# A change to a kernel

A Trainium2 kernel in Tile. Each change is traced through the code before it is run; then its result is given, and at the end why.

## The inputs

From the reference program:

~~~python
D_MODEL = 1024
BATCH = 1
SEQ = 256
DEPTH = 2
F32 = jnp.float32
GRID_W = 64
CTX_LEN = 256
EPS = 1e-6
LRU_WIDTH = D_MODEL // 2
LRU_BLOCKS = 8
LRU_BLOCK = LRU_WIDTH // LRU_BLOCKS
LRU_C = 8.0
CONV_W = 4
CONV_PAD = (2, 1)
GLA_HEADS = 4
GLA_DK = 64
GLA_DV = 128
GLA_KEY = GLA_HEADS * GLA_DK
GLA_VAL = GLA_HEADS * GLA_DV
GLA_RANK = 16
GLA_TAU = 16.0
GLA_CHUNK = 64
MIX_WIDTH = LRU_WIDTH + GLA_VAL
EVEN_SPLITS = (LRU_WIDTH, LRU_WIDTH, GLA_KEY, GLA_KEY, GLA_VAL, GLA_VAL, GLA_RANK, GLA_RANK)
EVEN_IN = sum(EVEN_SPLITS)
ATT_HEADS = 8
KV_HEADS = 2
Q_PER_KV = ATT_HEADS // KV_HEADS
HEAD_DIM = 128
ROPE_THETA = 10000.0
Q_BLOCK = 128
QKV_SPLITS = (ATT_HEADS * HEAD_DIM, KV_HEADS * HEAD_DIM, KV_HEADS * HEAD_DIM)
QKV_WIDTH = sum(QKV_SPLITS)
N_GROUPS = 4
EXPERTS_PER_GROUP = 4
N_EXPERTS = N_GROUPS * EXPERTS_PER_GROUP
EXPERT_HIDDEN = 512
TOP_K = 2
kernel_name = "hybrid_rglru_gla_gqa_hmoe_dit"
~~~

The reference program's inputs, by name, type and shape:

~~~text
x: float32 [1, 256, 1024]
c: float32 [1, 1024]
ctx: float32 [1, 256, 1024]
c_ctx: float32 [1024]
norm1: float32 [2, 1024]
norm2: float32 [2, 1024]
w_ada: float32 [2, 1024, 6144]
b_ada: float32 [2, 6144]
ev_w_in: float32 [1, 1024, 2592]
ev_conv_w: float32 [1, 4, 512]
ev_conv_b: float32 [1, 512]
ev_lru_wa: float32 [1, 2, 8, 64, 64]
ev_lru_ba: float32 [1, 2, 512]
ev_lru_wi: float32 [1, 2, 8, 64, 64]
ev_lru_bi: float32 [1, 2, 512]
ev_lru_lam: float32 [1, 2, 512]
ev_gla_wg: float32 [1, 2, 16, 256]
ev_gla_bg: float32 [1, 2, 256]
ev_gla_norm: float32 [1, 128]
ev_w_out: float32 [1, 1024, 1024]
od_w_qkv: float32 [1, 1024, 1536]
od_q_norm: float32 [1, 128]
od_k_norm: float32 [1, 128]
od_w_o: float32 [1, 1024, 1024]
moe_wg: float32 [2, 1024, 4]
moe_bg: float32 [2, 4]
moe_we: float32 [2, 1024, 16]
moe_be: float32 [2, 16]
moe_w1: float32 [2, 16, 1024, 512]
moe_w3: float32 [2, 16, 1024, 512]
moe_w2: float32 [2, 16, 512, 1024]
~~~

## The kernel

This version passes the check below. Parts that the changes do not touch are left out, as marked.

~~~python
from contextlib import ExitStack
import numpy as np
import concourse.bass as bass
import concourse.tile as tile
from concourse import mybir
from concourse._compat import with_exitstack
from concourse.masks import make_identity
F32 = mybir.dt.float32
F32R = mybir.dt.float32r
BF16 = mybir.dt.bfloat16
I32 = mybir.dt.int32
AF = mybir.ActivationFunctionType
ALU = mybir.AluOpType
AX = mybir.AxisListType
PSUM = bass.MemoryType.PSUM
DRAM = bass.MemoryType.DRAM
P = 128
D = 1024
KD = D // P
NTOK = 512
EPS = 1e-6
NE = 16
FAR = 16384.0
HEADS = 4
CH = 64
GELU_C = 0.7978845608028654
ADA_PER = 2
ADA_GAP = 8
N_TMP0 = 6
N_WIDE = 8
N_TMP1 = 21
N_ACC = 4
N_RAW = 4
N_SPLIT = 4
@with_exitstack
def backbone(ctx, tc, I, out, dbg=None):
    nc = tc.nc
    act, dve, pool, pe, sp = nc.scalar, nc.vector, nc.gpsimd, nc.tensor, nc.sync
    const = ctx.enter_context(tc.tile_pool(name="const", bufs=1))
    rt = ctx.enter_context(tc.tile_pool(name="rt", bufs=1))
    raw_p = ctx.enter_context(tc.tile_pool(name="raw", bufs=N_RAW))
    split_p = ctx.enter_context(tc.tile_pool(name="split", bufs=N_SPLIT))
    acc_p = ctx.enter_context(tc.tile_pool(name="acc", bufs=N_ACC, space=PSUM))
    aux_p = ctx.enter_context(tc.tile_pool(name="aux", bufs=3, space=PSUM))
    ada_p = ctx.enter_context(tc.tile_pool(name="ada", bufs=1, space=PSUM))
    dram = ctx.enter_context(tc.tile_pool(name="dram", bufs=1, space=DRAM))
    def D_(name, ap):
        if dbg is not None:
            dbg(name, ap)
    def acc():
        return acc_p.tile([P, 512], F32, tag="acc", name="acc")
    def aux():
        return aux_p.tile([P, 512], F32, tag="aux", name="aux")
    order, where = [], {}
    slots = [(raw_p, "raw")] * N_RAW
    def plan(key, src):
        where[key] = len(order)
        order.append((key, src))
    def plan_unit(name, w, b):
        for h in range(2):
            plan((name, b, h), w[b, :, h * 2048:(h + 1) * 2048])
    def ada_src(l, j, k):
        return I["w_ada"][l].rearrange("(p k) n -> p k n", k=KD)[:, k, j * 2048:(j + 1) * 2048]
    loaded = {}
    state = {"next": 0, "turn": 0}
    def feed(key):
        i = where[key]
        while state["next"] < min(len(order), i + len(slots)):
            k, src = order[state["next"]]
            pl, tag = slots[state["turn"] % len(slots)]
            r = pl.tile([P, 2048], F32, tag=tag, name="raw")
            sp.dma_start(r, src)
            loaded[k] = r
            state["next"] += 1
            state["turn"] += 1
        return loaded.pop(key)
    ada_left = [(l, j, k) for l in range(2) for j in range(3) for k in range(KD)]
    for _ in range(KD):
        plan(("ada", *ada_left[0]), ada_src(*ada_left.pop(0)))
    a_plan = []
    for n, b in enumerate((0, 1, 2, 3, 4)):
        for h in range(2):
            plan(("w_in", b, h), I["w_in"][b, :, h * 2048:(h + 1) * 2048])
# ... lines 84 to 88 left out
    def plan_ada(n):
        for a in ada_left[:n]:
            plan(("ada", *a), ada_src(*a))
        del ada_left[:n]
    plan_ada(ADA_GAP)
    def w13(n, l, e, h):
        w = I[("w1", "w3")[n]][l, e].rearrange("(p k) n -> p (k n)", k=KD)
        plan((n, l, e, h), w[:, h * 2048:(h + 1) * 2048])
    def w2_(l, e, h):
        w = I["w2"][l, e].rearrange("(p k) n -> p (k n)", k=4)
        plan((2, l, e, h), w[:, h * 2048:(h + 1) * 2048])
# ... lines 100 to 120 left out
    ident = const.tile([P, P], F32, name="ident")
    make_identity(nc, ident)
    cv = const.tile([P, KD, 2], F32, name="cv")
    sp.dma_start(cv, I["cvec"])
    n1c = const.tile([P, 2, KD], F32, name="n1c")
    sp.dma_start(n1c, I["n1c"])
    mod = [const.tile([P, 512], F32, name=f"mod{l}") for l in range(2)]
    for l in range(2):
        sp.dma_start(mod[l], I["bada"][l])
    cT = const.tile([P, KD, 42], F32, name="cT")
    pool.memset(cT, 0.0)
    ce = const.tile([P, KD, 2], F32, name="ce")
# ... lines 133 to 136 left out
    half_neg = const.tile([P, 16], F32, name="half_neg")
    pool.memset(half_neg, -0.5)
    def rsqrt(dst, ssum, n, scale):
        v = const.tile([P, n], F32, tag="rs_v", name="rs_v", bufs=3)
        dve.tensor_scalar(v, ssum, scale, EPS, op0=ALU.mult, op1=ALU.add)
        rsqrt_of(dst, v, n)
    def rsqrt_of(dst, v, n):
        t = const.tile([P, n], F32, tag="rs_t", name="rs_t", bufs=3)
        pool.tensor_tensor(dst, v, half_neg[:, 0:n], op=ALU.pow)
        dve.tensor_tensor(t, dst, dst, op=ALU.mult)
        dve.scalar_tensor_tensor(t, t, -0.5, v, op0=ALU.mult, op1=ALU.mult)
        dve.scalar_tensor_tensor(dst, t, 1.5, dst, op0=ALU.add, op1=ALU.mult)
    ada_ps = {}
    def ada_step(l, j, k):
        if k == 0:
            ada_ps["ps"] = ada_p.tile([P, 512], F32, tag="ada", name="ada")
        ps, b = ada_ps["ps"], 3 * l + j
        r = feed(("ada", l, j, k))
        for c in range(4):
            pe.matmul(ps[32 * c:32 * c + 32, :], cT[:, k, 10 - 2 * b:42 - 2 * b], r[:, c * 512:(c + 1) * 512],
                      start=(k == 0), stop=(k == KD - 1))
        if k == KD - 1:
            dve.tensor_tensor(mod[l], ps, mod[l], op=ALU.add)
    ada_todo = [(l, j, k) for l in range(2) for j in range(3) for k in range(KD)]
    def ada_go(n):
        for _ in range(min(n, len(ada_todo))):
            ada_step(*ada_todo.pop(0))
    def ada_cols(l):
        ps = aux()
        for q in range(4):
            pe.transpose(ps[:, q * P:(q + 1) * P], mod[l][:, q * P:(q + 1) * P], ident)
        v = ps.rearrange("p (q c r) -> p q c r", q=4, c=4)
        r0 = 6 * l
        A1 = const.tile([P, KD, 2], F32, name=f"A1{l}")
        B1 = const.tile([P, KD, 2], F32, name=f"B1{l}")
# ... lines 172 to 176 left out
        return A1, B1
    def rows(alloc, i, b, m, c, row_alloc=None):
        t = alloc("modc")
        pool.dma_start(t.rearrange("(c r) n -> c r n", r=32)[c:c + 2, 0, :],
                       m.rearrange("(c r) n -> c r n", r=32)[c:c + 2, 2 * b + i, :])
        out_ = []
        for h in range(2):
            r = (row_alloc or alloc)("row")
            pool.partition_broadcast(r, t[32 * (c + h):32 * (c + h) + 1, :])
            out_.append(r)
        return out_
    def carve(wide):
        left = []
        def take(name):
            if not left:
                w = wide(name)
                left.extend(w[:, m, :] for m in range(4))
            return left.pop(0)
        return take
    def scale2(alloc, l):
        n2 = alloc("n2")
        sp.dma_start(n2, I["n2rows"][l])
        dve.scalar_tensor_tensor(n2, mod[l], 1.0, n2, op0=ALU.add, op1=ALU.mult)
        return n2
    def split(src, on_act=True):
        hi = split_p.tile([P, 1024], F32R, tag="hi", name="whi")
        lo = split_p.tile([P, 1024], F32R, tag="lo", name="wlo")
        with tc.high_priority():
            if on_act:
                act.activation(hi, src, AF.Copy)
            else:
                dve.tensor_copy(hi, src)
            dve.tensor_tensor(lo, src, hi.bitcast(F32), op=ALU.subtract)
        return hi, lo
    def mm3(ps, a, b, first, last):
        pe.matmul(ps, a[0], b[0], start=first, stop=False)
        pe.matmul(ps, a[0], b[1], start=False, stop=False)
        pe.matmul(ps, a[1], b[0], start=False, stop=last)
    def unit_cols(name, b, hT, done, tokens_still, tiles=range(4), halves=(0, 1), after=None, on_act=True,
                  by_tile=False):
        hh, hl = hT
        pss = {m: acc() for m in tiles}
        for n, h in enumerate(halves):
            raw = feed((name, b, h))
            if by_tile and n == 1:
                parts = [split(raw[:, q * 1024:(q + 1) * 1024], on_act) for q in range(2)]
                for m in tiles:
                    for q, (wh, wl) in enumerate(parts):
                        for kk in range(2):
                            k = 4 * h + 2 * q + kk
                            tok = slice(m * P, (m + 1) * P)
                            w = [x[:, kk * 512:(kk + 1) * 512] for x in (wh, wl)]
                            mm3(pss[m], (hh[:, k, tok], hl[:, k, tok]), w, False, q + kk == 2)
                    done(m, pss[m])
                continue
            for q in range(2):
                wh, wl = split(raw[:, q * 1024:(q + 1) * 1024], on_act)
                for m in tiles:
                    for kk in range(2):
                        k = 4 * h + 2 * q + kk
                        first, last = n + q + kk == 0, n + q + kk == 3
                        tok = slice(m * P, (m + 1) * P)
                        if tokens_still:
                            w = [x[:, kk * 512:(kk + 1) * 512] for x in (wh, wl)]
                            mm3(pss[m], (hh[:, k, tok], hl[:, k, tok]), w, first, last)
                        else:
                            w = [x[:, kk * 512 + m * P:kk * 512 + (m + 1) * P] for x in (wh, wl)]
                            mm3(pss[m], w, (hh[:, k, :], hl[:, k, :]), first, last)
                    if n + q == 2:
                        done(m, pss[m])
            if after:
                after()
    xres = const.tile([P, 4, D], F32, name="xres")
    def norm_T(l, hp, wide):
        ss = const.tile([P, 4], F32, name=f"ss1{l}")
        rs = const.tile([P, 4], F32, name=f"rs1{l}")
        hhi = hp.tile([P, KD, NTOK], F32R, tag="hhi", name="hhi")
        hlo = hp.tile([P, KD, NTOK], F32R, tag="hlo", name="hlo")
        for t in range(4):
            jk = split_p.tile([P, D], F32R, tag="hi", name="jk")
            act.activation(jk, xres[:, t, :], AF.Square, accum_out=ss[:, t:t + 1])
            rsqrt(rs[:, t:t + 1], ss[:, t:t + 1], 1, 1.0 / D)
        xn = []
        for t in range(4):
            x = xres[:, t, :] if l == 0 else hp.tile([P, D], F32, tag="x4", name=f"xn{t}", bufs=4)
            dve.tensor_scalar(x, xres[:, t, :], rs[:, t:t + 1], None, op0=ALU.mult)
            xn.append(x)
        xts = []
# ... lines 265 to 273 left out
        if l == 0:
            ada_go(KD)
        A1, B1 = ada_cols(l)
        for k, xt in enumerate(xts):
            for i, sl in ((1, slice(0, 256)), (0, slice(256, 512))):
                dve.tensor_scalar(xt[:, sl], xt[:, sl], A1[:, k, i:i + 1], B1[:, k, i:i + 1],
                                  op0=ALU.mult, op1=ALU.add)
# ... lines 281 to 283 left out
    rwt = rt.tile([P, 2, KD, 20], F32, name="rwt")
    rbt = rt.tile([P, 2, 20], F32, name="rbt")
    pri = rt.tile([P, 4], F32, name="pri")
    tri = rt.tile([P, 2, P], BF16, name="tri")
    iota = rt.tile([P, P], F32, name="iota")
    tid = rt.tile([P, 4], F32, name="tid")
    def load_router():
        sp.dma_start(rwt, I["rw"])
        sp.dma_start(rbt, I["rb"])
        sp.dma_start(pri, I["pri"])
        sp.dma_start(iota, I["iota"])
        sp.dma_start(tid, I["tid"])
        pool.memset(tri, 1.0)
        pool.affine_select(tri[:, 0, :], tri[:, 0, :], pattern=[[1, P]], compare_op=ALU.is_gt, fill=0.0,
                           base=0, channel_multiplier=-1)
    h2d = {l: dram.tile([(4, 2)[l] * P, D], F32, name=f"h2d{l}") for l in range(2)}
    yd = {l: dram.tile([2 * (4, 2)[l] * P, D], F32, name=f"yd{l}") for l in range(2)}
    class Route:
        pass
    ssq = rt.tile([P, 4, 2], F32, name="ssq")
    def square(t, n):
        jk = split_p.tile([P, D], F32R, tag="hi", name="jk")
        act.activation(jk[:, 0:512], xres[:, t, n * 512:(n + 1) * 512], AF.Square, accum_out=ssq[:, t, n:n + 1])
        if n == 0:
            dve.tensor_scalar(ssq[:, t, 0:1], ssq[:, t, 0:1], 1.0 / D, EPS, op0=ALU.mult, op1=ALU.add)
        else:
            dve.scalar_tensor_tensor(ssq[:, t, 1:2], ssq[:, t, 1:2], 1.0 / D, ssq[:, t, 0:1],
                                     op0=ALU.mult, op1=ALU.add)
    def mod2(l, wide, tmp, streams):
        n2 = scale2(tmp, l)
        A2, B2 = {}, {}
        cut = carve(wide)
        for i in streams:
            A2[i] = rows(tmp, i, 3 * l + 2, n2, 0, cut)
        for i in streams:
            B2[i] = rows(tmp, i, 3 * l + 1, mod[l], 2, cut)
        return A2, B2
    def route(l, NT, tmp, stream, h2_of, AB):
        R = Route()
        t0 = 4 - NT
        A2, B2 = AB
        pl = ada_p.tile([P, 512], F32, tag="ada", name="pl") if l else acc()
        R.h2 = {}
        def tile_(t):
            i = stream(t)
            x = xres[:, t0 + t, :]
            rs = rt.tile([P, 1], F32, tag=f"r2{t}", name="r2")
            rsqrt_of(rs, ssq[:, t0 + t, 1:2], 1)
            h2 = R.h2[t] = h2_of(t)
            hv = h2.rearrange("q (k p) -> q p k", k=KD)
            for n in range(2):
                a = tmp("xa2")
                dve.scalar_tensor_tensor(a, x[:, n * 512:(n + 1) * 512], rs, A2[i][n], op0=ALU.mult, op1=ALU.mult)
                dve.tensor_tensor(hv[:, n * 64:(n + 1) * 64, :], a.rearrange("q (p k) -> q p k", k=KD),
                                  B2[i][n].rearrange("q (p k) -> q p k", k=KD), op=ALU.add)
            if l == 0:
                sp.dma_start(h2d[l][t * P:(t + 1) * P, :], h2)
            for hf in range(2):
                ps = aux()
                for kk in range(4):
                    k = 4 * hf + kk
                    pe.transpose(ps[:, kk * P:(kk + 1) * P], h2[:, k * P:(k + 1) * P], ident)
                hT = tmp("h2T")
                act.activation(hT, ps, AF.Copy)
                for kk in range(4):
                    pe.matmul(pl[:, t * 20:(t + 1) * 20], hT[:, kk * P:(kk + 1) * P], rwt[:, l, 4 * hf + kk, :],
                              start=(hf + kk == 0), stop=(4 * hf + kk == 7))
        R.tile = tile_
        R.finish = lambda: route_end(R, l, NT, pl)
        return R
    def route_end(R, l, NT, pl):
        NTK = NT * P
        def st(name, *shape):
            return rt.tile([P, NT, *shape], F32, tag=name, name=name)
        lg = st("lg", 20)
        dve.tensor_tensor(lg, pl[:, 0:NT * 20].rearrange("p (t e) -> p t e", t=NT),
                          rbt[:, l:l + 1, :].to_broadcast([P, NT, 20]), op=ALU.add)
        pri3 = pri.unsqueeze(1).to_broadcast([P, NT, 4])
        def bc(a, n=4):
            return a.to_broadcast([P, NT, n])
        def first_max(x, nm):
            m, eq, km, oh = st(nm + "m", 1), st(nm + "e", 4), st(nm + "k", 1), st(nm + "o", 4)
            dve.tensor_reduce(m, x, axis=AX.X, op=ALU.max)
            dve.tensor_tensor(eq, x, bc(m), op=ALU.is_equal)
            dve.tensor_tensor(eq, eq, pri3, op=ALU.mult)
            dve.tensor_reduce(km, eq, axis=AX.X, op=ALU.max)
            dve.tensor_tensor(oh, pri3, bc(km), op=ALU.is_equal)
            return m, oh
# ... lines 372 to 383 left out
        M = [st(f"M{k}", 4, 4) for k in range(2)]
# ... lines 385 to 388 left out
        M = [m.rearrange("p t g e -> p t (g e)") for m in M]
        Mb = rt.tile([P, NT, NE], BF16, tag="Mb", name="Mb")
# ... lines 391 to 407 left out
        cnt = rt.tile([P, 1], F32, tag="cnt", name="cnt")
        R.cnt = rt.tile([P, 1], I32, tag="cnti", name="cnti")
        dve.tensor_reduce(cnt, pp[:, 64:64 + NE], axis=AX.X, op=ALU.max)
        dve.tensor_copy(R.cnt, cnt)
        def prepare():
            tp_ = st("tp_", NE)
            R.pk = [st(f"pk{k}", 1) for k in range(2)]
            R.vals = []
            for k in range(2):
                dve.tensor_tensor(tp_, M[k], pos, op=ALU.mult)
                dve.tensor_reduce(R.pk[k], tp_, axis=AX.X, op=ALU.add)
                v = rt.tile([P, NT, 3, NE], F32, tag=f"vals{k}", name=f"vals{k}")
                row = rt.tile([P, NT], F32, tag=f"dst{k}", name=f"dst{k}")
                dve.tensor_scalar(row, tid[:, 0:NT], float(k * NTK), None, op0=ALU.add)
                for n, s in enumerate((tid[:, 0:NT], row, wq[k].rearrange("p t o -> p (t o)"))):
                    dve.tensor_tensor(v[:, :, n, :], M[k], s.unsqueeze(2).to_broadcast([P, NT, NE]), op=ALU.mult)
                R.vals.append(v)
        def tables(base, nm):
            ps = aux()
            for n in range(2 * NT):
                t, k = n // 2, n % 2
                oh = rt.tile([P, P], F32, tag="oh", name="oh", bufs=2)
                dve.tensor_scalar(oh, iota, float(base), R.pk[k][:, t, :], op0=ALU.add, op1=ALU.is_equal)
                pe.matmul(ps[:, 0:48], oh, R.vals[k][:, t].rearrange("p a e -> p (a e)"),
                          start=(n == 0), stop=(n == 2 * NT - 1))
            w = rt.tile([P, NE], F32, tag=nm + "w", name=nm + "w")
            ix = rt.tile([P, 2 * NE], I32, tag=nm + "i", name=nm + "i")
            far = rt.tile([P, 2 * NE], F32, tag=nm + "f", name=nm + "f")
            dve.tensor_scalar(far, ps[:, 0:32], 0.0, FAR, op0=ALU.is_equal, op1=ALU.mult)
            dve.scalar_tensor_tensor(far, ps[:, 0:32], -1.0, far, op0=ALU.add, op1=ALU.add)
            dve.tensor_copy(ix, far)
            dve.tensor_copy(w, ps[:, 32:48])
            return ix, w
        R.M, R.pos, R.wq, R.prepare, R.tables = M, pos, wq, prepare, tables
        return R
    def gather(l, dst, idx):
        n = h2d[l].shape[0]
        pool.indirect_dma_start(out=dst, out_offset=None, in_=h2d[l],
                                in_offset=bass.IndirectOffsetOnAxis(ap=idx, axis=0),
                                bounds_check=n - 1, oob_is_err=False)
    def scatter(l, idx, src):
        n = yd[l].shape[0]
        pool.indirect_dma_start(out=yd[l], out_offset=bass.IndirectOffsetOnAxis(ap=idx, axis=0),
                                in_=src, in_offset=None, bounds_check=n - 1, oob_is_err=False)
    def spare(l, wk, d4, e, jx, jw):
        ci = wk.tile([P, 2], I32, tag="ci", name="ci")
        cw = wk.tile([P, 1], F32, tag="cw", name="cw")
        dve.tensor_copy(ci[:, 0:1], jx[:, bass.ds(e, 1)])
        dve.tensor_copy(ci[:, 1:2], jx[:, bass.ds(e + NE, 1)])
        dve.tensor_copy(cw, jw[:, bass.ds(e, 1)])
        xg = d4("xgv")
        pool.memset(xg, 0.0)
        gather(l, xg, ci[:, 0:1])
        xT = d4("xTv")
        for hf in range(2):
            ps = aux()
            for kk in range(4):
                k = 4 * hf + kk
                pe.transpose(ps[:, kk * P:(kk + 1) * P], xg[:, k * P:(k + 1) * P], ident)
            act.activation(xT[:, hf * 512:(hf + 1) * 512], ps, AF.Copy)
        he = wk.tile([P, 4, P], F32, tag="he", name="hev")
        for m in range(4):
            ps = aux()
            for n, w in enumerate((I["w1"], I["w3"])):
                wt = d4("wv")
                src = w[l, bass.ds(e, 1)].rearrange("o (p k) n -> (o p) k n", k=KD)
                sp.dma_start(wt.rearrange("p (k n) -> p k n", k=KD), src[:, :, m * P:(m + 1) * P])
                for k in range(KD):
                    pe.matmul(ps[:, n * P:(n + 1) * P], xT[:, k * P:(k + 1) * P], wt[:, k * P:(k + 1) * P],
                              start=(k == 0), stop=(k == KD - 1))
            sl = wk.tile([P, 512], F32, tag="sl", name="slv")
            act.activation(sl[:, 0:P], ps[:, 0:P], AF.Silu)
            dve.tensor_tensor(he[:, m, :], sl[:, 0:P], ps[:, P:2 * P], op=ALU.mult)
        ps = aux()
        for k in range(4):
            pe.transpose(ps[:, k * P:(k + 1) * P], he[:, k, :], ident)
        hT = wk.tile([P, 512], F32, tag="sl", name="hTv")
        act.activation(hT, ps, AF.Copy)
        y = d4("yv")
        for m in range(4):
            wt = d4("wv")
            src = I["w2"][l, bass.ds(e, 1)].rearrange("o (k p) n -> (o p) k n", p=P)
            sp.dma_start(wt.rearrange("p (k n) -> p k n", k=4), src[:, :, m * 256:(m + 1) * 256])
            ps = aux()
            for k in range(4):
                pe.matmul(ps[:, 0:256], hT[:, k * P:(k + 1) * P], wt[:, k * 256:(k + 1) * 256],
                          start=(k == 0), stop=(k == 3))
            act.activation(y[:, m * 256:(m + 1) * 256], ps[:, 0:256], AF.Copy, scale=cw)
        scatter(l, ci[:, 1:2], y)
    for t in range(4):
        src = I["ctx"] if t < 2 else I["x"]
        sp.dma_start(xres[:, t, :], src[(t % 2) * P:(t % 2 + 1) * P, :])
    pa = ExitStack()
    hp = pa.enter_context(tc.tile_pool(name="hp", bufs=1))
    tp = pa.enter_context(tc.tile_pool(name="tp", bufs=N_TMP0))
    wp = pa.enter_context(tc.tile_pool(name="wp", bufs=N_WIDE))
    def tmp(name="t"):
        return tp.tile([P, 512], F32, tag="t", name=name)
    def wide(name="w"):
        return wp.tile([P, 2072], F32, tag="w", name=name)[:, 0:2048].rearrange("p (m n) -> p m n", m=4)
    hT = norm_T(0, hp, wide)
    pcol = const.tile([P, 4, 12], F32, name="pcol")
# ... lines 510 to 512 left out
    hb = const.tile([P, 4, 4], F32, name="hb")
    dve.tensor_scalar(hb, pcol[:, :, 5:9], 0.5, None, op0=ALU.mult)
    lam = pcol[:, :, 9:11]
    sp4, nsp4, e_, w_, w2s, s_ = (const.tile([P, 4, 2], F32, name=f"lam{n}") for n in range(6))
# ... lines 517 to 531 left out
    xa = wp.tile([P, 4, 518], F32, tag="w", name="xa")
# ... lines 533 to 535 left out
    def take_xa(m, ps):
        v = xa[:, m, :].rearrange("p (s n) -> p s n", s=2)
        act.activation(v[:, :, 2:258], ps.rearrange("p (s n) -> p s n", s=2), AF.Copy)
        u3 = u[:, m, :].rearrange("p (s n) -> p s n", s=2)
        dve.tensor_scalar(u3, v[:, :, 0:256], pcol[:, m, 0:1], pcol[:, m, 4:5], op0=ALU.mult, op1=ALU.add)
        for j in range(1, 4):
            dve.scalar_tensor_tensor(u3, v[:, :, j:j + 256], pcol[:, m, j:j + 1], u3,
                                     op0=ALU.mult, op1=ALU.add)
# ... lines 544 to 573 left out
    gbc = const.tile([P, 2, 2], F32, name="gbc")
    sp.dma_start(gbc, I["gbc"])
    gnb = const.tile([P, P], F32, name="gnb")
    sp.dma_start(gnb, I["gnb"])
    msk = const.tile([P, 2, P], I32, name="msk")
    sp.dma_start(msk, I["gmask"])
    wlr = hp.tile([P, KD, 32], F32, name="wlr")
# ... lines 581 to 585 left out
    def take_qk(m, ps):
        with tc.high_priority():
            act.activation(qk[:, m, :], ps, AF.Copy)
# ... lines 589 to 591 left out
    for kk in range(2):
# ... lines 593 to 620 left out
    dec = const.tile([P, 4, 8], F32, name="dec")
    for d in range(2):
        dd = slice(2 * d, 2 * d + 2)
        g4 = g[:, dd, :].rearrange("p n (c i) -> p (n c) i", i=CH)
        last = g4[:, :, CH - 1:CH] if d == 0 else g4[:, :, 0:1]
# ... lines 626 to 635 left out
    def take_v(m, ps):
        with tc.high_priority():
            act.activation(vt[:, m, :], ps, AF.Copy)
    unit_cols("w_in", 2, hT, take_v, True, after=lambda: ada_go(ADA_PER))
    kdT = wide("kdT")
    for n in range(4):
# ... lines 642 to 645 left out
    S = {}
    for d in range(2):
        seq = list(range(8)) if d == 0 else [3, 2, 1, 0, 7, 6, 5, 4]
        for ct in range(2):
            n4 = 2 * d + ct
            dsb = [aux(), aux()]
            for c in seq[:-1]:
                pr, t = c % 2, c // 2
                row = slice(pr * CH, (pr + 1) * CH)
                for hp_ in range(2):
                    h = 2 * ct + hp_
                    pe.matmul(dsb[pr][hp_ * CH:(hp_ + 1) * CH, t * P:(t + 1) * P],
                              kdT[row, n4, t * P + hp_ * CH:t * P + (hp_ + 1) * CH],
                              vt[row, t, h * P:(h + 1) * P], start=True, stop=True)
            st = xres[:, n4, :].rearrange("p (c e) -> p c e", c=8)
            for n, c in enumerate(seq[:-1]):
                nx = seq[n + 1]
                ds = dsb[c % 2][:, (c // 2) * P:(c // 2 + 1) * P]
# ... lines 664 to 670 left out
    def take_r(m, ps):
        th = sg[:, m, :]
        act.activation(th, ps, AF.Tanh, scale=0.5)
        dve.scalar_tensor_tensor(th, th, 1.0, ps, op0=ALU.add, op1=ALU.mult)
        th3 = th.rearrange("p (h e) -> p h e", h=4)
        dve.scalar_tensor_tensor(th3, th3, 0.5, gnb.unsqueeze(1).to_broadcast([P, 4, P]),
                                 op0=ALU.mult, op1=ALU.mult)
    unit_cols("w_in", 3, hT, take_r, True, after=lambda: ada_go(ADA_PER))
    oss = const.tile([P, 16], F32, name="oss")
    ors = const.tile([P, 16], F32, name="ors")
    ob = wide("ob")
    for tpr in range(2):
        for pr in range(2):
            row = slice(pr * CH, (pr + 1) * CH)
            at = {}
            for d in range(2):
# ... lines 687 to 689 left out
                for ti in range(2):
                    tok = slice((2 * tpr + ti) * P, (2 * tpr + ti + 1) * P)
                    for ct in range(2):
                        pe.matmul(ps[:, (2 * ti + ct) * P:(2 * ti + ct + 1) * P],
                                  kg[row, 2 * d + ct, tok], qg[row, 2 * d + ct, tok], start=True, stop=True)
                dve.copy_predicated(a.rearrange("p (n i) -> p n i", n=4),
                                    msk[:, d:d + 1, :].to_broadcast([P, 4, P]),
# ... lines 697 to 699 left out
            for ti in range(2):
                t = 2 * tpr + ti
                for ct in range(2):
                    h = 2 * ct + pr
                    reg = slice((2 * ti + ct) * P, (2 * ti + ct + 1) * P)
                    ops = [(ps[:, reg], at[d][:, reg], vt[:, t, h * P:(h + 1) * P], False) for d in range(2)]
                    for cp in range(2):
                        c = 2 * t + cp
                        dirs = [d for d in range(2) if c != (0, 3)[d]]
                        for d in dirs:
                            ops.append((ps[cp * CH:(cp + 1) * CH, reg], qg[row, 2 * d + ct, c * CH:(c + 1) * CH],
                                        S[d, ct][row, c, :], d == dirs[-1]))
                    for n, (o, l, r, last) in enumerate(ops):
                        pe.matmul(o, l, r, start=(n == 0), stop=last)
            o, jk = ob[:, 2 * tpr + pr, :], tmp("jk")
            act.activation(o, ps, AF.Copy)
            for ti in range(2):
                for ct in range(2):
                    reg = slice((2 * ti + ct) * P, (2 * ti + ct + 1) * P)
                    n = (2 * tpr + ti) * 4 + 2 * ct + pr
                    act.activation(jk[:, 0:P], o[:, reg], AF.Square, accum_out=oss[:, n:n + 1])
    rsqrt(ors, oss, 16, 1.0 / P)
    mhi = hp.tile([P, KD, NTOK], F32R, tag="hhi", name="mhi")
    mlo = hp.tile([P, KD, NTOK], F32R, tag="hlo", name="mlo")
    yb = sg
    for t in range(4):
        for h in range(4):
            n = 4 * t + h
            ct, pr = h // 2, h % 2
            reg = slice((2 * (t % 2) + ct) * P, (2 * (t % 2) + ct + 1) * P)
            hs_ = slice(h * P, (h + 1) * P)
            dve.scalar_tensor_tensor(yb[:, t, hs_], ob[:, 2 * (t // 2) + pr, reg], ors[:, n:n + 1],
                                     sg[:, t, hs_], op0=ALU.mult, op1=ALU.mult)
    ya = hsum[0]
    def take_ga(m, ps):
        x2, x3 = tmp("ga2"), tmp("ga3")
        act.activation(x2, ps, AF.Square)
        dve.tensor_scalar(x2, x2, 0.044715, 1.0, op0=ALU.mult, op1=ALU.add)
        dve.tensor_tensor(x3, x2, ps, op=ALU.mult)
        act.activation(x3, x3, AF.Tanh, scale=GELU_C)
        dve.scalar_tensor_tensor(x3, x3, 1.0, ps, op0=ALU.add, op1=ALU.mult)
        dve.scalar_tensor_tensor(ya[:, m, :], x3, 0.5, ya[:, m, :], op0=ALU.mult, op1=ALU.mult)
    unit_cols("w_in", 4, hT, take_ga, False, after=lambda: ada_go(ADA_PER))
    for b in range(4):
        ps = aux()
# ... lines 745 to 752 left out
    for t in range(4):
        src = I["ctx"] if t < 2 else I["x"]
        pool.dma_start(xres[:, t, :], src[(t % 2) * P:(t % 2 + 1) * P, :])
    cut = carve(wide)
    g1 = [rows(tmp, i, 1, mod[0], 0, cut) for i in range(2)]
    AB = mod2(0, wide, tmp, (0, 1))
    h2x = {}
    def h2_of(t):
        if t % 2 == 0:
            h2x[t // 2] = wide("h2x").rearrange("p m n -> p (m n)").rearrange("p (t d) -> p t d", t=2)
        return h2x[t // 2][:, t % 2, :]
    for n in range(2):
        if n == 1:
            R = route(0, 4, tmp, lambda t: int(t < 2), h2_of, AB)
        def add_res(t, ps, n=n):
            y = tmp("y")
            sl = slice(n * 512, (n + 1) * 512)
            dve.tensor_tensor(y, ps, g1[int(t < 2)][n], op=ALU.mult)
            dve.tensor_tensor(xres[:, t, sl], xres[:, t, sl], y, op=ALU.add)
            square(t, n)
            if n == 1:
                R.tile(t)
                ada_go(ADA_GAP // 4)
        unit_cols("w_out", n, (mhi, mlo), add_res, True, halves=(1, 0), by_tile=(n == 1))
    for t in range(4):
        D_(f"x1{t}", xres[:, t, :])
    R.finish()
    pa.close()
    pm = ExitStack()
    wk = pm.enter_context(tc.tile_pool(name="wk", bufs=2))
    def d4(name):
        return wk.tile([P, D], F32, tag="d4", name=name, bufs=5)
    R.prepare()
    ix, wgt = R.tables(0, "t0")
    rv = nc.values_load(R.cnt[0:1, 0:1], min_val=0, max_val=NTOK)
    with tc.If(rv > P):
        for base in range(P, NTOK, P):
            jx, jw = R.tables(base, "tv")
            with tc.For_i(0, NE, 1) as e:
                spare(0, wk, d4, e, jx, jw)
    xs, hs = {}, {}
    def prep_x(e):
        xg = d4("xg")
        if e < 5:
            pool.memset(xg, 0.0)
        gather(0, xg, ix[:, e:e + 1])
        xh = wk.tile([P, KD, P], F32R, tag="xh", name="xh")
        xl = wk.tile([P, KD, P], F32R, tag="xl", name="xl")
        for hf in range(2):
            ps = aux()
            for kk in range(4):
                k = 4 * hf + kk
                pe.transpose(ps[:, kk * P:(kk + 1) * P], xg[:, k * P:(k + 1) * P], ident)
            a, b = (x[:, 4 * hf:4 * hf + 4, :].rearrange("p k n -> p (k n)") for x in (xh, xl))
            act.activation(a, ps, AF.Copy)
            dve.tensor_tensor(b, ps, a.bitcast(F32), op=ALU.subtract)
        xs[e] = xh, xl
    def hidden(e, n, h):
        if h == 0:
            hs[e, n] = acc()
        raw = feed((n, 0, e, h))
        xh, xl = xs[e]
        for q in range(2):
            wh, wl = split(raw[:, q * 1024:(q + 1) * 1024])
            for kk in range(2):
                k = 4 * h + 2 * q + kk
                mm3(hs[e, n], (xh[:, k, :], xl[:, k, :]), [x[:, kk * 512:(kk + 1) * 512] for x in (wh, wl)],
                    k == 0, k == KD - 1)
    prep_x(0)
    prep_x(1)
    hidden(0, 0, 0)
    for e in range(NE):
        hidden(e, 0, 1)
        sl = wk.tile([P, 512], F32, tag="sl", name="sl")
        act.activation(sl, hs[e, 0], AF.Silu)
        hidden(e, 1, 0)
        hidden(e, 1, 1)
        he = wk.tile([P, 4, P], F32, tag="he", name="he")
        dve.tensor_tensor(he.rearrange("q k p -> q p k"), sl.rearrange("q (p k) -> q p k", k=4),
                          hs[e, 1].rearrange("q (p k) -> q p k", k=4), op=ALU.mult)
        ps = aux()
        for k in range(4):
            pe.transpose(ps[:, k * P:(k + 1) * P], he[:, k, :], ident)
        hh = wk.tile([P, 512], F32R, tag="hh", name="hh")
        hl = wk.tile([P, 512], F32R, tag="hl", name="hl")
        act.activation(hh, ps, AF.Copy)
        dve.tensor_tensor(hl, ps, hh.bitcast(F32), op=ALU.subtract)
        if e + 1 < NE:
            hidden(e + 1, 0, 0)
        py = [acc(), acc()]
        for h in range(2):
            raw = feed((2, 0, e, h))
            for q in range(2):
                wh, wl = split(raw[:, q * 1024:(q + 1) * 1024])
                k = 2 * h + q
                ks = slice(k * P, (k + 1) * P)
                for n in range(2):
                    ws = slice(n * 512, (n + 1) * 512)
                    mm3(py[n], (hh[:, ks], hl[:, ks]), (wh[:, ws], wl[:, ws]), k == 0, k == 3)
        if e + 2 < NE:
            prep_x(e + 2)
        y = d4("y")
        for n in range(2):
            act.activation(y[:, n * 512:(n + 1) * 512], py[n], AF.Copy, scale=wgt[:, e:e + 1])
        scatter(0, ix[:, NE + e:NE + e + 1], y)
    def rowt(name):
        return wk.tile([P, 512], F32, tag="g2", name=name, bufs=5)
    g2 = [rows(rowt, i, 2, mod[0], 2) for i in range(2)]
    def add_moe(l, d4, t, NT, g2):
        ya, yb = d4("ya"), d4("yb")
        for k, y in ((0, ya), (1, yb)):
            act.dma_start(y, yd[l][(k * NT + t) * P:(k * NT + t + 1) * P, :])
        dve.tensor_tensor(ya, ya, yb, op=ALU.add)
        for n in range(2):
            sl = slice(n * 512, (n + 1) * 512)
            x = xres[:, 4 - NT + t, sl]
            dve.tensor_tensor(ya[:, sl], ya[:, sl], g2[n], op=ALU.mult)
            dve.tensor_tensor(x, x, ya[:, sl], op=ALU.add)
    for t in range(4):
        add_moe(0, d4, t, 4, g2[int(t < 2)])
    pm.close()
    for t in range(4):
        D_(f"x2{t}", xres[:, t, :])
    pb = ExitStack()
    hp1 = pb.enter_context(tc.tile_pool(name="hp1", bufs=1))
    tp1 = pb.enter_context(tc.tile_pool(name="tp1", bufs=N_TMP1))
    def tmp1(name="t"):
        return tp1.tile([P, 512], F32, tag="t", name=name)
    def wide1(name):
        return hp1.tile([P, 4, 512], F32, tag="xw", name=name, bufs=2)
    rope = hp1.tile([P, 2, 2, 64], F32, name="rope")
    pool.dma_start(rope, I["rope"])
    qkn = hp1.tile([P, 2, P], F32, name="qkn")
    pool.dma_start(qkn, I["qkn"])
    hT = norm_T(1, hp1, wide1)
    def heads(raw, w, n, t):
        hs_ = hp1.tile([P, n], F32, tag="hs", name="hs", bufs=4)
        rs = hp1.tile([P, n], F32, tag="hr", name="hr", bufs=4)
        jk = hp1.tile([P, P], F32, tag="jk", name="jk", bufs=2)
        y = tmp1("hy")
        for h in range(n):
            act.activation(jk, raw[:, h * P:(h + 1) * P], AF.Square, accum_out=hs_[:, h:h + 1])
        rsqrt(rs, hs_, n, 1.0 / P)
        for h in range(n):
            sl = slice(h * P, (h + 1) * P)
            dve.scalar_tensor_tensor(y[:, sl].rearrange("p (two j) -> p j two", two=2),
                                     raw[:, sl].rearrange("p (j two) -> p j two", two=2), rs[:, h:h + 1],
                                     qkn[:, w, :].rearrange("p (j two) -> p j two", two=2),
                                     op0=ALU.mult, op1=ALU.mult)
# ... lines 902 to 916 left out
    def take_kv(t, ps):
        r = tmp1("kv")
        act.activation(r, ps, AF.Copy)
        vv[t] = r[:, 256:512]
        z = heads(r, 1, 2, t)
        pt = aux()
        for g in range(2):
            pe.transpose(pt[:, g * P:(g + 1) * P], z[:, g * P:(g + 1) * P], ident)
        for g in range(2):
            act.activation(kT[g][:, t * P:(t + 1) * P], pt[:, g * P:(g + 1) * P], AF.Copy)
    unit_cols("w_qkv", 2, hT, take_kv, True)
    qT = {}
    def take_q(b):
        def f(t, ps):
            r = tmp1("q")
            act.activation(r, ps, AF.Copy)
            z = heads(r, 0, 4, t)
            pt = aux()
            for h in range(4):
                pe.transpose(pt[:, h * P:(h + 1) * P], z[:, h * P:(h + 1) * P], ident)
            qT[b, t] = tmp1("qT")
            act.activation(qT[b, t], pt, AF.Copy)
        return f
    for b in range(2):
        unit_cols("w_qkv", b, hT, take_q(b), True, (2, 3))
    ohi = hp1.tile([P, KD, 256], F32R, tag="hhi", name="ohi")
    olo = hp1.tile([P, KD, 256], F32R, tag="hlo", name="olo")
    SC = float(P) ** -0.5
    for h in range(8):
        b, g = h // 4, h // 4
        pT = {}
        for t in (2, 3):
            ps = acc()
            pe.matmul(ps, qT[b, t][:, (h % 4) * P:(h % 4 + 1) * P], kT[g], start=True, stop=True)
            mx = hp1.tile([P, 1], F32, tag="mx", name="mx", bufs=4)
            sm = hp1.tile([P, 1], F32, tag="sm", name="sm", bufs=4)
            dve.tensor_reduce(mx, ps, axis=AX.X, op=ALU.max)
            dve.tensor_scalar(mx, mx, -SC, None, op0=ALU.mult)
            p = tmp1("p")
            act.activation(p, ps, AF.Exp, scale=SC, bias=mx, accum_out=sm)
            dve.reciprocal(sm, sm)
            dve.tensor_scalar(p, p, sm, None, op0=ALU.mult)
# ... lines 959 to 971 left out
        dve.tensor_tensor(olo[:, h, :], po[:, 0:256], ohi[:, h, :].bitcast(F32), op=ALU.subtract)
    ada_go(100)
    g1 = rows(tmp1, 0, 4, mod[1], 0)
    AB = mod2(1, wide1, tmp1, (0,))
    for n in range(2):
        if n == 1:
            R = route(1, 2, tmp1, lambda t: 0, lambda t: xres[:, t, :], AB)
        def add_res1(t, ps, n=n):
            y = tmp1("y")
            x = xres[:, 2 + t, n * 512:(n + 1) * 512]
            dve.tensor_tensor(y, ps, g1[n], op=ALU.mult)
            dve.tensor_tensor(x, x, y, op=ALU.add)
            square(2 + t, n)
            if n == 1:
                R.tile(t)
        unit_cols("w_o", n, (ohi, olo), add_res1, True, (0, 1), by_tile=(n == 1))
    R.finish()
    pb.close()
    pm = ExitStack()
    wk = pm.enter_context(tc.tile_pool(name="wk1", bufs=2))
    HC = P // 2
    def d4b(name):
        return wk.tile([P, D], F32, tag="d4", name=name, bufs=5)
    def rowt1(name):
        return wk.tile([P, 512], F32, tag="g2", name=name, bufs=3)
    g2 = rows(rowt1, 0, 5, mod[1], 2)
    rv = nc.values_load(R.cnt[0:1, 0:1], min_val=0, max_val=2 * P)
    with tc.If(rv > HC):
        z = d4b("z")
        pool.memset(z, 0.0)
        for t in range(4):
            pool.dma_start(yd[1][t * P:(t + 1) * P, :], z)
        for t in range(2):
            pool.dma_start(h2d[1][t * P:(t + 1) * P, :], R.h2[t])
        R.prepare()
        for base in range(HC, 2 * P, P):
            jx, jw = R.tables(base, "tv")
            with tc.For_i(0, NE, 1) as e:
                spare(1, wk, d4b, e, jx, jw)
        for t in range(2):
            add_moe(1, d4b, t, 2, g2)
    mt = rt.tile([P, 2, NE], F32, name="mt")
    pm_ = rt.tile([P, 2, NE], F32, name="pm_")
    wt = rt.tile([P, 2, NE], F32, name="wt")
    tw = rt.tile([P, 2, NE], F32, name="tw")
    dve.tensor_tensor(mt, R.M[0], R.M[1], op=ALU.add)
    dve.scalar_tensor_tensor(pm_, R.pos, 1.0, mt, op0=ALU.add, op1=ALU.mult)
    dve.tensor_scalar(pm_, pm_, -1.0, None, op0=ALU.add)
    OH, CT = [], {}
    for t in range(2):
        oh = wk.tile([P, NE, HC], F32, name=f"OH{t}", bufs=1)
# ... lines 1023 to 1027 left out
        dve.tensor_tensor(dst, R.M[k], R.wq[k].to_broadcast([P, 2, NE]), op=ALU.mult)
    dve.tensor_tensor(wt, wt, tw, op=ALU.add)
    xT = {}
    def gather_pair(p):
        x = wk.tile([P, KD, P], F32, tag="xT", name="xT")
        for hf in range(2):
            ps = ada_p.tile([P, 512], F32, tag="ada", name="gat")
            for kk in range(4):
                k = 4 * hf + kk
                for t in range(2):
                    pe.matmul(ps[:, kk * P:(kk + 1) * P], R.h2[t][:, k * P:(k + 1) * P],
                              OH[t][:, 2 * p:2 * p + 2, :].rearrange("p e s -> p (e s)"),
                              start=(t == 0), stop=(t == 1))
# ... lines 1041 to 1045 left out
    OW = []
    for t in range(2):
        ow = wk.tile([P, NE, HC], F32, name=f"OW{t}", bufs=1)
        pool.tensor_tensor(ow, OH[t], wt[:, t, :].unsqueeze(2).to_broadcast([P, NE, HC]), op=ALU.mult)
        OW.append(ow)
    def both(ps, p, lhsT, raws, sl, first, last):
        for o in range(2):
            pe.matmul(ps[o * HC:(o + 1) * HC, :], lhsT[:, o * HC:(o + 1) * HC], raws[o][:, sl], start=first, stop=last)
    for p in range(NE // 2):
# ... lines 1055 to 1057 left out
        for n in range(2):
            for h in range(2):
                raws = [feed((n, 1, 2 * p + o, h)) for o in range(2)]
                for kk in range(4):
                    k = 4 * h + kk
                    both(ps_[n], p, xT[p][:, k, :], raws, slice(kk * 512, (kk + 1) * 512), k == 0, k == KD - 1)
        sl = wk.tile([P, 512], F32, tag="sl", name="sl")
        act.activation(sl, ps_[0], AF.Silu)
        he = wk.tile([P, 4, P], F32, tag="he", name="he")
        dve.tensor_tensor(he.rearrange("q k p -> q p k"), sl.rearrange("q (p k) -> q p k", k=4),
                          ps_[1].rearrange("q (p k) -> q p k", k=4), op=ALU.mult)
        ps = ada_p.tile([P, 512], F32, tag="ada", name="heT")
        for k in range(4):
            pe.transpose(ps[:, k * P:(k + 1) * P], he[:, k, :], ident)
        hT_ = wk.tile([P, 512], F32, tag="hT", name="hT")
        act.activation(hT_, ps, AF.Copy)
        ps = ada_p.tile([P, 512], F32, tag="ada", name="cT")
        for t in range(2):
            pe.transpose(ps[:, t * P:(t + 1) * P], OW[t][:, 2 * p:2 * p + 2, :].rearrange("p e s -> p (e s)"), ident)
        ct_ = wk.tile([P, 256], F32, tag="ct", name="ct")
        act.activation(ct_, ps[:, 0:256], AF.Copy)
        py = [aux(), aux()]
        for h in range(2):
            raws = [feed((2, 1, 2 * p + o, h)) for o in range(2)]
            for kk in range(2):
                k = 2 * h + kk
                for n in range(2):
                    both(py[n], p, hT_[:, k * P:(k + 1) * P], raws,
                         slice(kk * D + n * 512, kk * D + (n + 1) * 512), k == 0, k == 3)
        y = wk.tile([P, D], F32, tag="y", name="y")
        for n in range(2):
# ... lines 1089 to 1093 left out
    for t in range(2):
        for n in range(2):
            sl = slice(n * 512, (n + 1) * 512)
            y = wk.tile([P, 512], F32, tag="sl", name="yo")
            x = xres[:, 2 + t, sl]
            dve.tensor_tensor(y, total[t][n], g2[n], op=ALU.mult)
            dve.tensor_tensor(x, x, y, op=ALU.add)
            sp.dma_start(out[0, t * P:(t + 1) * P, sl], x)
    pm.close()
_OUT_SHAPE = (1, 256, 1024)
# ... lines 1104 to 1121 left out
    def units(w, cols):
        w = w.reshape(KD, P, -1).transpose(1, 0, 2)
        return np.stack([w[:, :, c:c + 512].reshape(P, KD * 512) for c in cols])
# ... lines 1125 to 1137 left out
    rows = [*i["ev_conv_w"][0], i["ev_conv_b"][0], *i["ev_lru_ba"][0], *i["ev_lru_bi"][0], *i["ev_lru_lam"][0]]
# ... lines 1139 to 1155 left out
    same = j // CH == q // CH
# ... lines 1157 to 1169 left out
def kernel(**inputs):
    import concourse.bacc as bacc
    from concourse.bass_utils import run_bass_kernel_spmd
    feeds = _layout({k: np.asarray(v) for k, v in inputs.items()})
    nc = bacc.Bacc("TRN2", target_bir_lowering=False, num_devices=1)
    aps = {k: nc.dram_tensor(f"in_{k}_dram", v.shape, mybir.dt.from_np(v.dtype), kind="ExternalInput").ap()
           for k, v in feeds.items()}
    out = nc.dram_tensor("out_0_dram", _OUT_SHAPE, F32, kind="ExternalOutput").ap()
    with tile.TileContext(nc) as tc:
        backbone(tc, aps, out)
    r = run_bass_kernel_spmd(nc, [{f"in_{k}_dram": v for k, v in feeds.items()}], core_ids=[0])
    return r.results[0]["out_0_dram"]
~~~

## The check

Each version is built for the chip and then run in the instruction-level simulator with its race detector on. The run must end, and the outputs must be finite and agree with the reference within bounds. A version can fail by a data race, a semaphore race, a deadlock, NaN or inf, wrong values, a read of memory that it has not written, or a refusal by the build. The simulator fills memory that was never written with NaN and refuses most reads of bytes that still belong to an earlier tile. Tile gives a tile its slot at its first write; tiles of one tag take their slots in the order in which the code first writes them, while other ready work may be reordered; a deadlock over slots is found when the kernel is built. The race detector takes semaphore waits and drains, with what follows from them, as order. Queue order serves between TensorE's matmuls and transposes, except in the row-tile case below; on another engine it does not order a compute instruction's write after an earlier compute instruction's read, whatever the distance. It also counts as data races, when nothing orders them, two engines on one PSUM bank and 32-partition quadrant, reads included; two matmuls from different row tiles of one tiling mode into one bank and quadrant; and two Pool instructions in which different Q7 cores both read or both write the same 16 partitions, the cores being counted from each operand's start partition. A wait on an engine's compute instruction covers its earlier compute instructions. Most reads of SBUF or PSUM bytes last written under another tensor's name are refused, padding included.

## Change 1, to the kernel above

~~~diff
--- before.py
+++ after.py
@@ -26,6 +26,7 @@
 GELU_C = 0.7978845608028654
 ADA_PER = 2
 ADA_GAP = 8
+LAG = 1
 N_TMP0 = 6
 N_WIDE = 8
 N_TMP1 = 21
@@ -62,7 +63,7 @@
     def ada_src(l, j, k):
         return I["w_ada"][l].rearrange("(p k) n -> p k n", k=KD)[:, k, j * 2048:(j + 1) * 2048]
     loaded = {}
-    state = {"next": 0, "turn": 0}
+    state = {"next": 0, "turn": 0, "high": True}
     def feed(key):
         i = where[key]
         while state["next"] < min(len(order), i + len(slots)):
@@ -201,7 +202,9 @@
     def split(src, on_act=True):
         hi = split_p.tile([P, 1024], F32R, tag="hi", name="whi")
         lo = split_p.tile([P, 1024], F32R, tag="lo", name="wlo")
-        with tc.high_priority():
+        with ExitStack() as high:
+            if state["high"]:
+                high.enter_context(tc.high_priority())
             if on_act:
                 act.activation(hi, src, AF.Copy)
             else:
@@ -216,19 +219,21 @@
                   by_tile=False):
         hh, hl = hT
         pss = {m: acc() for m in tiles}
+        if by_tile:
+            parts = []
+            for h in halves:
+                raw = feed((name, b, h))
+                parts += [(4 * h + 2 * q, *split(raw[:, q * 1024:(q + 1) * 1024], on_act)) for q in range(2)]
+            for m in tiles:
+                tok = slice(m * P, (m + 1) * P)
+                for n, (k0, wh, wl) in enumerate(parts):
+                    for kk in range(2):
+                        w = [x[:, kk * 512:(kk + 1) * 512] for x in (wh, wl)]
+                        mm3(pss[m], (hh[:, k0 + kk, tok], hl[:, k0 + kk, tok]), w, n + kk == 0, n + kk == 4)
+                done(m, pss[m])
+            return
         for n, h in enumerate(halves):
             raw = feed((name, b, h))
-            if by_tile and n == 1:
-                parts = [split(raw[:, q * 1024:(q + 1) * 1024], on_act) for q in range(2)]
-                for m in tiles:
-                    for q, (wh, wl) in enumerate(parts):
-                        for kk in range(2):
-                            k = 4 * h + 2 * q + kk
-                            tok = slice(m * P, (m + 1) * P)
-                            w = [x[:, kk * 512:(kk + 1) * 512] for x in (wh, wl)]
-                            mm3(pss[m], (hh[:, k, tok], hl[:, k, tok]), w, False, q + kk == 2)
-                    done(m, pss[m])
-                continue
             for q in range(2):
                 wh, wl = split(raw[:, q * 1024:(q + 1) * 1024], on_act)
                 for m in tiles:
@@ -338,6 +343,8 @@
                                   B2[i][n].rearrange("q (p k) -> q p k", k=KD), op=ALU.add)
             if l == 0:
                 sp.dma_start(h2d[l][t * P:(t + 1) * P, :], h2)
+        def logits(t):
+            h2 = R.h2[t]
             for hf in range(2):
                 ps = aux()
                 for kk in range(4):
@@ -348,7 +355,7 @@
                 for kk in range(4):
                     pe.matmul(pl[:, t * 20:(t + 1) * 20], hT[:, kk * P:(kk + 1) * P], rwt[:, l, 4 * hf + kk, :],
                               start=(hf + kk == 0), stop=(4 * hf + kk == 7))
-        R.tile = tile_
+        R.tile, R.logits = tile_, logits
         R.finish = lambda: route_end(R, l, NT, pl)
         return R
     def route_end(R, l, NT, pl):
@@ -772,8 +779,12 @@
             square(t, n)
             if n == 1:
                 R.tile(t)
-                ada_go(ADA_GAP // 4)
+                if t >= LAG:
+                    R.logits(t - LAG)
         unit_cols("w_out", n, (mhi, mlo), add_res, True, halves=(1, 0), by_tile=(n == 1))
+    for t in range(4 - LAG, 4):
+        ada_go(ADA_GAP // LAG)
+        R.logits(t)
     for t in range(4):
         D_(f"x1{t}", xres[:, t, :])
     R.finish()
@@ -784,12 +795,8 @@
         return wk.tile([P, D], F32, tag="d4", name=name, bufs=5)
     R.prepare()
     ix, wgt = R.tables(0, "t0")
-    rv = nc.values_load(R.cnt[0:1, 0:1], min_val=0, max_val=NTOK)
-    with tc.If(rv > P):
-        for base in range(P, NTOK, P):
-            jx, jw = R.tables(base, "tv")
-            with tc.For_i(0, NE, 1) as e:
-                spare(0, wk, d4, e, jx, jw)
+    def rowt(name):
+        return wk.tile([P, 512], F32, tag="g2", name=name, bufs=5)
     xs, hs = {}, {}
     def prep_x(e):
         xg = d4("xg")
@@ -818,11 +825,19 @@
                 k = 4 * h + 2 * q + kk
                 mm3(hs[e, n], (xh[:, k, :], xl[:, k, :]), [x[:, kk * 512:(kk + 1) * 512] for x in (wh, wl)],
                     k == 0, k == KD - 1)
+    state["high"] = False
     prep_x(0)
     prep_x(1)
+    rv = nc.values_load(R.cnt[0:1, 0:1], min_val=0, max_val=NTOK)
+    with tc.If(rv > P):
+        for base in range(P, NTOK, P):
+            jx, jw = R.tables(base, "tv")
+            with tc.For_i(0, NE, 1) as e:
+                spare(0, wk, d4, e, jx, jw)
     hidden(0, 0, 0)
     for e in range(NE):
         hidden(e, 0, 1)
+        state["high"] = True
         sl = wk.tile([P, 512], F32, tag="sl", name="sl")
         act.activation(sl, hs[e, 0], AF.Silu)
         hidden(e, 1, 0)
@@ -851,13 +866,12 @@
                     mm3(py[n], (hh[:, ks], hl[:, ks]), (wh[:, ws], wl[:, ws]), k == 0, k == 3)
         if e + 2 < NE:
             prep_x(e + 2)
+        if e == 4:
+            g2 = [rows(rowt, i, 2, mod[0], 2) for i in range(2)]
         y = d4("y")
         for n in range(2):
             act.activation(y[:, n * 512:(n + 1) * 512], py[n], AF.Copy, scale=wgt[:, e:e + 1])
         scatter(0, ix[:, NE + e:NE + e + 1], y)
-    def rowt(name):
-        return wk.tile([P, 512], F32, tag="g2", name=name, bufs=5)
-    g2 = [rows(rowt, i, 2, mod[0], 2) for i in range(2)]
     def add_moe(l, d4, t, NT, g2):
         ya, yb = d4("ya"), d4("yb")
         for k, y in ((0, ya), (1, yb)):
@@ -985,6 +999,8 @@
             if n == 1:
                 R.tile(t)
         unit_cols("w_o", n, (ohi, olo), add_res1, True, (0, 1), by_tile=(n == 1))
+    for t in range(2):
+        R.logits(t)
     R.finish()
     pb.close()
     pm = ExitStack()
~~~

### Trace

1. The diff, hunk by hunk.
- `LAG = 1`: a new constant.
- `state["high"]`: a Python flag, no memory.
- `split`: the priority context becomes conditional. The tags "hi" and "lo" of `split_p` are as before.
- `unit_cols`: the `by_tile` path now makes all splits first, then runs one m at a time. It touches "hi", "lo", "raw" and "acc".
- `route`: `tile_` is cut in two, and transposes, "h2T" and the `pl` matmuls move to `logits(t)`.
- `add_res`: `R.logits(t - LAG)` for t >= 1 replaces `ada_go(2)`. A tail loop does `ada_go(8)` and `logits(3)`.
- MoE 0: `rowt` moves up, the `If` moves behind `prep_x(0)` and `prep_x(1)`, the flag toggles, and `g2` is made at e == 4.
- Layer 1: `R.logits(0)` and `R.logits(1)` run after the units.

2. Values of the new matmul order. With `halves=(1, 0)` the parts have k0 = 4, 6, 0, 2. In the first trip n + kk = 0 gives k = 4 with start. In the last trip n = 3, kk = 1 gives n + kk = 4 with stop. But n = 3, kk = 1 is not the only pair whose sum could matter: n is at most 3 and kk at most 1, so sum 4 occurs once and sum 0 once. All eight k are covered, 4 to 7 and 0 to 3. The flags are sound.

3. Feed order. `feed((name, b, h))` is called for h = 1 then h = 0, as before. The ada keys were planned in a fixed order, and the `ada_go(2)` calls become one `ada_go(8)` after `w_out` 1. The previous calls also came after both raw halves of that unit were fed, so the sequence of keys is unchanged. The feed order closes.

4. Slots of "hi" in `w_out` n = 1. `N_SPLIT = 4`. The new list `parts` makes 2 halves x 2 q = 4 `whi` tiles and 4 `wlo` tiles. Each is read by the matmuls of m = 0, 1, 2 and 3, so none is released before its m = 3 matmuls. Formerly the second half held only 2 such tiles through the m loop and left 2 slots. Who else wants "hi" during the loop? `square` does: `jk = split_p.tile([P, D], F32R, tag="hi", name="jk")`. Its write is the same `act.activation` that gives `accum_out=ssq[:, t, n:n + 1]`.

5. Question: can `square(0, 1)` run before m = 3? The `jk` of t = 0 comes fifth in tag "hi" after the four parts. All four slots are held until the m = 3 matmuls that read the first part. So `square(0, 1)` waits for matmuls of m = 2 and m = 3. This alone is only a delay, provided these matmuls need nothing that comes from `square(0, 1)`.

6. What m = 2 and m = 3 need. They read `mhi`, `mlo` and parts, all ready. They write `pss[2]` and `pss[3]`, tag "acc", `N_ACC = 4`. The tiles now get slots at first writes inside the m loop. Formerly all four were first written in the first half, before any `done`.
- m = 0: `pss[0]` is first written, then `done(0)`: y, `square(0,1)`, `R.tile(0)`. No logits, since t = 0 < LAG.
- m = 1: `pss[1]` is first written, then `done(1)`: y, `square(1,1)`, `R.tile(1)`, `R.logits(0)`.
- m = 2: `pss[2]` is first written.
- m = 3: `pss[3]` is first written.

7. Question: where does `pl` fall? In layer 0, `pl = ada_p.tile(...) if l else acc()` gives an "acc" tile. Its first write is the matmul `pe.matmul(pl[:, t * 20:(t + 1) * 20], hT[...], ...)` in `logits(0)`. So the order of first writes in tag "acc" is `pss[0]`, `pss[1]`, `pl`, `pss[2]`, `pss[3]`. Tiles of one tag are first written in code order, so `pss[2]` cannot be first written before `pl`.

8. What `pl` needs. The matmul reads "h2T", copied from transposes of `R.h2[0]`. `R.h2[0]` is written by `tile_(0)` through `a`, which takes `rs`. `rs` comes from `rsqrt_of(rs, ssq[:, t0 + t, 1:2], 1)`. That value is made by `square(0, 1)`: the activation writes `ssq[:, 0, 1:2]` and DVE combines it. So `pl` needs the activation that writes `jk`.

9. The chain closed: `jk` of t = 0 waits for a "hi" slot; that slot waits for the m = 2 and m = 3 matmuls; those wait for the first writes of `pss[2]` and `pss[3]`; `pss[2]` waits for `pl` in tag order; `pl` waits for `h2[0]`; `h2[0]` waits for `ssq`; `ssq` is written with `jk`. Could a slot of "hi" be free from elsewhere? Earlier users are the splits and `jk` tiles of n = 0, which precede the parts; the four parts take every one of the four slots. Could priority break it? Neither `high_priority` nor reordering of ready work creates a slot or lets `pss[2]` pass `pl`. The cycle stands.

10. Is the slot count of "acc" an escape? After `pss[0]` and `pss[1]`, two slots can be free, and `pss[0]` is released once y(0) is written. Free space is not what blocks; the place of `pl` in the order is. If `pl` were counted from its `acc()` call, it would stand ahead of even `pss[0]`, which only tightens the cycle.

11. Layer 1 with `by_tile`: tiles are (0, 1), parts are again 4. `square(2, 1)` waits for the m = 1 matmuls. `pl` is an `ada_p` tile there, and `logits` comes after both units, so `pss[1]` follows `pss[0]` at once. After m = 1 the parts are released and `jk` gets a slot. No cycle there.

12. MoE 0. `prep_x(0)` and `prep_x(1)` fill the two "xh" and two "xl" slots before the `If`. `spare` uses "ci", "cw", "he", "sl" and "d4", none of them "xh" or "xl", and the two `xg` tiles are read by their transposes without needing the `If`. The four `g2` rows plus modc users share "g2" with bufs=5: modc, row, row, modc, row, row is six tiles; the first modc is released after its two broadcasts, so the sixth has a slot.

13. Operands. `logits` reads `R.h2[t]`, written by `tile_(t)` under its own tile name; for l = 1 it is `xres`, unchanged until after the experts. `partition_broadcast` and the row DMAs keep their engines and memories. `g2` reads `mod[0]`, finished long before. Parts of `route_end` are left out, but the cycle does not pass through them.

14. Weighing. The value and feed changes close. The slot cycle in `w_out` n = 1 depends only on 4 parts against `N_SPLIT = 4`, the `jk` in tag "hi", and `pl` between `pss[1]` and `pss[2]` in tag "acc". It holds for every schedule and would be met when the kernel is built. The forecast is a deadlock over slots.

Verdict before the run: it deadlocks (chance of passing: 4 in 100).

### Result

The version deadlocked.

~~~text
DeadlockException: Deadlock detected!
Tile jk_1949 (needed by I-1950, InstActivation from kernel.py::311) is waiting for a slot of tag 'hi' of pool 'split' (bufs=4); all of that tag's slots are held by whi_1904, whi_1908, whi_1914, whi_1918.
Tile raw_3075 (needed by I-3076, InstDMACopy from kernel.py::73) is waiting for a slot of tag 'raw' (without tag= or offset=, a tile's tag is its name) of pool 'raw' (bufs=4); all of that tag's slots are held by raw_2193, raw_2199, raw_2205, raw_3053.
If the tiles on a line above must be live at the same time, raise bufs= for their tag or give some of them another tag.
  line 1194, in kernel: with tile.TileContext(nc) as tc:
~~~

## Trying a fix

Steps 4 to 9 found it: jk_1949, written by I-1950 in square, needs a fifth slot of "hi" (bufs=4) while whi_1904, whi_1908, whi_1914 and whi_1918 are the four parts. The scratch can leave that tag; the dead y suffices in both layers. The raw_3075 line likely follows.

~~~diff
--- before.py
+++ after.py
@@ -307,7 +307,6 @@
         pass
     ssq = rt.tile([P, 4, 2], F32, name="ssq")
-    def square(t, n):
-        jk = split_p.tile([P, D], F32R, tag="hi", name="jk")
-        act.activation(jk[:, 0:512], xres[:, t, n * 512:(n + 1) * 512], AF.Square, accum_out=ssq[:, t, n:n + 1])
+    def square(t, n, jk):
+        act.activation(jk, xres[:, t, n * 512:(n + 1) * 512], AF.Square, accum_out=ssq[:, t, n:n + 1])
         if n == 0:
             dve.tensor_scalar(ssq[:, t, 0:1], ssq[:, t, 0:1], 1.0 / D, EPS, op0=ALU.mult, op1=ALU.add)
@@ -777,5 +776,5 @@
             dve.tensor_tensor(y, ps, g1[int(t < 2)][n], op=ALU.mult)
             dve.tensor_tensor(xres[:, t, sl], xres[:, t, sl], y, op=ALU.add)
-            square(t, n)
+            square(t, n, y)
             if n == 1:
                 R.tile(t)
@@ -996,5 +995,5 @@
             dve.tensor_tensor(y, ps, g1[n], op=ALU.mult)
             dve.tensor_tensor(x, x, y, op=ALU.add)
-            square(2 + t, n)
+            square(2 + t, n, y)
             if n == 1:
                 R.tile(t)
~~~

The squares go into y, whose last reader is the add into xres that the activation already needs, so no slot or byte is added and "hi" holds just the four parts. The sums are unchanged in meaning. y lives slightly longer in "t", without a cycle. The remaining risk is a second fault in the moved expert code, such as the "d4" slots that prep_x reuses unfilled from e = 5, or in left-out lines. Chance of passing: 80 in 100.

The patched version passed the check.

The run confirms that the cycle is gone from the build and that outputs pass; the patched version was not run on a chip. The patch cures the fault and keeps the change; `y` merely stays live until the square. Step 11 found no cycle in layer 1, and no run tested that hunk alone. Calling every layer 0 `R.logits` after the unit, as layer 1 does, would also break the cycle, at the cost of their interleaving.

## Why change 1 failed

The deciding rule is the check's own: tiles of one tag are first written in code order, so `pl` between `pss[1]` and `pss[2]` in "acc" holds back the matmuls that would release the parts. Before the change only the second half's two `whi` tiles were held through the m loop, and all four `pss` tiles had been written in the first half.

On a chip. The build stops while the instructions are being ordered, so no program exists and nothing reaches a chip.

The trace in hindsight. Steps 4 to 9 decided it, and they hold. The message confirms the "hi" half exactly; the "acc" link fits but is not printed. Step 7 rests on the stated first-write order, and step 10 tests the other reading, in which `pl` counts from its `acc()` call. The passing kernel rules that reading out: it too calls `acc()` for `pl` before `pss[0]`, and `pl` needs the result of `pss[0]`, so under it that kernel would deadlock as well. The patched version keeps the matmul flags, the feed order, the moved `If` and the early `g2`, so the doubts of steps 2, 3 and 12 are settled for the simulator. The trace named no second fault, and the run showed none.

To carry over. When a loop is changed to hold more tiles of one tag across a callback, count them against `bufs`, and look for scratch tiles of that tag inside the callback. Then follow whether the holders' last readers wait on the callback's result, be it by data, for a slot or, as here, through the first-write order of another tag.
